# A change to a kernel

A Trainium2 kernel in raw Bass. Each change is traced through the code before it is run; then its result is given, and at the end why.

## The inputs

From the reference program:

~~~python
D_MODEL = 1024
BATCH = 1
SEQ = 256
DEPTH = 1
CHUNK = 64
EPS = 1e-6
RWKV_HEAD = 64
RWKV_HEADS = 8
RWKV_WIDTH = RWKV_HEADS * RWKV_HEAD
DECAY_LORA = 64
ICLR_LORA = 64
GATE_LORA = 128
GN_EPS = 64e-5
MLSTM_HEADS = 4
MLSTM_DK = 64
MLSTM_DV = 128
MLSTM_QK = MLSTM_HEADS * MLSTM_DK
MLSTM_WIDTH = MLSTM_HEADS * MLSTM_DV
CONV_WIDTH = 4
GATE_SOFTCAP = 15.0
MIX_WIDTH = RWKV_WIDTH + MLSTM_WIDTH
RWKV_COLS = 3 * RWKV_WIDTH + DECAY_LORA + ICLR_LORA + GATE_LORA
MLSTM_COLS = 2 * MLSTM_QK + 2 * MLSTM_WIDTH + 2 * MLSTM_HEADS
IN_COLS = RWKV_COLS + MLSTM_COLS
N_GROUPS = 4
EXPERTS_PER_GROUP = 8
N_EXPERTS = N_GROUPS * EXPERTS_PER_GROUP
TOP_K = 2
D_EXPERT = 256
DEPTH_2 = 2
N_EVEN = (DEPTH_2 + 1) // 2
N_ODD = DEPTH_2 // 2
GLA_HEADS = 4
GLA_DK = 64
GLA_DV = 128
GLA_RANK = 16
GLA_TAU = 16.0
GLA_CHUNK = 64
GLA_QK = GLA_HEADS * GLA_DK
GLA_V = GLA_HEADS * GLA_DV
SWA_HEADS = 8
SWA_KV_HEADS = 2
SWA_HEAD_DIM = 64
SWA_GROUP = SWA_HEADS // SWA_KV_HEADS
WINDOW = 128
def setup_inputs(seed=0):
    out = dict(first_inputs(seed))
    for name, value in second_inputs(seed + 1).items():
        if name != "x":
            out[name + "_2"] = value
    return out
def setup_inputs(seed=0):
    import zlib
    import numpy as np
    out = dict(_drawn_inputs(seed))
    spreads = {}
    factors = {'ada_b': 4.535,
     'mix_norm_w': 8.0,
     'rwkv_w_up': 25.304,
     'rwkv_k_k': 200.0,
     'rwkv_k_a': 4.478,
     'rwkv_gn_w': 64.0,
     'rwkv_gn_b': 200.0,
     'mlstm_conv_b': 200.0,
     'mlstm_i_b': 64.0,
     'mlstm_hn_w': 64.0,
     'ffn_norm_w': 34.528,
     'moe_b_group': 64.0,
     'moe_b_router': 64.0,
     'final_norm_w': 2.718,
     'gla_b_gate_2': 8.0,
     'gla_norm_w_2': 23.933,
     'attn_sinks_2': 200.0,
     'rwkv_w0': 8.0,
     'mlstm_conv_w': 8.0,
     'mlstm_f_b': 8.0,
     'ada_b_2': 2.956,
     'rel_bias_2': 20.594,
     'pool_scale_2': 5.947}
    for name, (base, spread) in spreads.items():
        noise = np.random.default_rng([zlib.crc32(name.encode()), seed]).standard_normal(out[name].shape)
        drawn = base * np.exp(spread * noise) if base else spread * noise
        out[name] = __import__('jax').numpy.asarray(drawn.astype(out[name].dtype))
    for name, factor in factors.items():
        out[name] = (out[name] * factor).astype(out[name].dtype)
    return out
~~~

## The kernel

This version passes the check below. Parts that the changes do not touch are left out, as marked.

~~~python
from contextlib import ExitStack
import concourse.bass as bass
from concourse import mybir
F32 = mybir.dt.float32
BF16 = mybir.dt.bfloat16
F32R = mybir.dt.float32r
I32 = mybir.dt.int32
ALU = mybir.AluOpType
ACT = mybir.ActivationFunctionType
AX_X = mybir.AxisListType.X
P = 128
D = 1024
SEQ = 256
TT = SEQ // P
KT = D // P
CH = 64
# ... lines 17 to 23 left out
FE = 256
SLOT = 2048
RING = 8
# ... lines 27 to 30 left out
CAPQ = P // QE
ITEMS = [("main", 0), ("main", 1), ("over", 0), ("main", 2), ("main", 3), ("over", 1), ("main", 4), ("main", 5),
         ("over", 2), ("main", 6), ("over", 3), ("main", 7)]
NI = len(ITEMS)
# ... lines 35 to 40 stand in the diff
GLA_H, GLA_DV = 4, 128
SWA_H = 8
N_BUCKETS, MAX_DIST, WINDOW = 32, 128, 128
# ... lines 44 to 51 stand in the diff
    "w.col1": 8, "w.col2": 9, "w.col3": 10, "w.col4": 11, "w.col5": 12, "w.col6": 13, "r.u": 2, "r.sqrt": 3,
    "r.sig": 11, "r.gtok": 12, "r.exp": 15, "r.pad": 19, "r.tok": 21, "i.a": 40, "o.hT0": 4, "o.hT1": 8,
    "q.sq0": 1, "q.sq1": 2, "q.a": 6, "e.lgt": 1, "e.expg": 2, "e.expd": 3, "f.sq0": 1, "bn.sq0": 1, "f.sq1": 2, "bn.sq1":
    2, "bn.a": 6, "bg.glr": 1, "bg.zb": 3, "bg.ln": 6, "bg.exp": 8, "bg.pad": 10, "bg.ket": 11, "bp.a": 13,
    "bs.hi0": 1, "bs.hi1": 2, "bs.exp0": 3, "bs.hi2": 6, "bs.exp1": 8, "bs.pt": 12, "bs.hi3": 13, "bo.hT": 4,
    "l0.sq0": 1, "l0.sq1": 2, "l0.a": 6, "pn.sq0": 1, "pn.sq1": 2, "pn.a": 6, "l1.sq0": 1, "l1.sq1": 2,
    "l1.a": 6, "z.sq0": 1, "z.sq1": 2, "n.ss0": 1, "n.ss1": 2, "n.xn0": 3, "n.xn1": 4, "n.mod": 7, "n.vh": 9,
    "n.v": 11, "w.prmc": 1, "w.gb": 2, "w.pre": 2, "m.conv": 16, "m.rows": 23, "m.z": 32, "m.pt": 38, "m.ss":
    48, "m.s": 50, "w.shift": 23, "r.sq": 2, "w.mod": 27, "r.kmod": 6, "r.scan": 10, "r.pend": 13, "r.bh": 14,
    "r.bend": 15, "r.q": 18, "r.bon": 19, "i.done": 56, "y.sub0": 3, "y.var0": 6, "y.done0": 9, "y.sub1": 12,
    "y.var1": 15, "y.done1": 18, "o.gate": 1, "o.x0": 5, "q.ss0": 1, "q.xn0": 2, "o.x1": 9, "q.ss1": 3,
    "q.xn1": 4, "q.mod": 4, "q.vh": 6, "q.v": 8, "e.lgt": 1, "e.g": 4, "e.d": 22, "e.cw": 31, "e.mk": 32, "e.pick": 52, "e.rk": 57, "f.mod": 2, "f.x0": 6,
    "f.ss0": 7, "f.n0": 8, "f.x1": 12, "bn.ss0": 1, "f.ss1": 13, "bn.xn0": 2, "f.n1": 14, "f.own1": 18, "bn.ss1": 3,
    "bn.xn1": 4, "bn.mod": 4, "bn.vh": 6, "bn.v": 8, "bg.scan": 4, "bg.kt": 6, "bg.kend": 8, "bg.at": 10,
    "bg.state": 22, "bg.ss": 26, "bg.y": 31, "bs.sub0": 6, "bs.sub1": 14, "bs.den": 18, "bs.y": 21, "bo.lo":
    4, "bo.len": 5, "bo.x0": 9, "l0.ss0": 1, "l0.xn0": 2, "bo.x1": 13, "l0.ss1": 3, "l0.xn1": 4, "l0.mod": 4,
    "l0.vh": 6, "l0.v": 8, "l0.x0": 12, "pn.ss0": 1, "pn.xn0": 2, "l0.x1": 16, "pn.ss1": 3, "pn.xn1": 4,
# ... lines 69 to 72 left out
    "e.lgt": 1, "e.rt": 2, "e.rank": 3, "bn.t": 4, "bg.lr": 1, "bg.z": 2, "bg.at0": 3, "bg.tr": 5, "bg.ds": 6, "bg.o": 7, "bs.s0": 1,
    "bs.pt0": 7, "bs.o": 13, "l0.t": 4, "pn.t": 4, "pp.mm": 4, "l1.t": 4,
}
class Counter:
    def __init__(self, eng, sem, n=0):
        self.eng, self.sem, self.n = eng, sem, n
    def link(self, ins):
        self.n += 1
        ins.then_inc(self.sem, 1)
        self.eng.wait_ge(self.sem, self.n)
# ... lines 83 to 85 left out
    def at(self, name):
        assert STEP[name] == self.n, (name, self.n)
def program(nc, A, out):
    ctx = ExitStack()
    with ctx:
# ... lines 91 to 94 left out
        ps = ctx.enter_context(nc.psum_tensor("ps", [P, 8, 512], F32))
# ... lines 96 to 105 left out
        macc, macc_r = sb_twice("macc", [P, 3, D])
        gate1, gate1_r = sb_twice("gate1", [P, 2, D])
        KB = 256
        arena, arena_r = sb_twice("arena", [P, 91 * KB])
        def area(kb, words):
            return arena[:, int(kb * KB):int(kb * KB) + words]
# ... lines 112 to 162 left out
        rowp = macc[:, 0:2, :].rearrange("p v n -> p (v n)")[:, 0:1536].rearrange("p (i n) -> p i n", i=3)
        gate_b = sb("gate_b", [36, 2])
        bon = sb("bon", [P, TT, 8])
        mrow = arena[0:64, 14 * KB:20 * KB].rearrange("p (i t) -> p i t", i=6)
        sel4 = arena[0:4, 20 * KB:22 * KB].rearrange("p (h n) -> p h n", h=4)
        v = {s: sem("v_" + s) for s in "c n w m r i s p y o q e f bn bp bg bs bo l0 pn pp l1 z".split()}
        a = {s: sem("a_" + s) for s in "c n w m r i s o q e f bn bp bg bs bo l0 pn l1 z".split()}
        g = {s: sem("g_" + s) for s in "c n m r y q f bn bp bg l0 pn pp l1 z".split()}
        t = {s: sem("t_" + s) for s in "n w m r i o q e bn bg bs bo l0 pn pp l1".split()}
        ring_in = [sem(f"ring_in{i}") for i in range(RING)]
# ... lines 173 to 183 left out
        lw, cum, av, pcum, pinv, kn, kx, sq, kmod, bh, kh, bend, kend, rkp = (tmp(i) for i in range(14))
# ... lines 185 to 203 left out
        iota = area(36.5, P)
        rx = area(10, 512)
# ... lines 206 to 218 stand in the diff
        mod2 = early[:, 256:320].rearrange("p (m n) -> p m n", m=4)
        norm2_c = prm_c[:, 56:88].rearrange("p (m n) -> p m n", m=4)
# ... lines 221 to 231 left out
        gv_row = [macc[:, 1, 512:1024], area(12, 512), macc[:, 1, 512:1024], macc[:, 0, 0:512], macc[:, 0, 512:1024],
                  macc[:, 1, 0:512]]
        sink_b = area(37.75, 8)
        w_glr = area(38.5, KT * 16).rearrange("p (t n) -> p t n", t=KT)
        w_gg = arena[0:16, 39 * KB:40 * KB]
# ... lines 237 to 241 left out
        glr_t = arena[0:16, 17 * KB:18 * KB]
        swm = area(18, 64)
        f2 = lambda kb: area(kb, 512).rearrange("p (i t) -> p i t", i=2)
        zb, az, nb2, eb, enb, kend2 = (f2(kb) for kb in (40, 42, 44, 46, 48, 50))
        ket = area(52, 512).rearrange("p (a n) -> p a n", a=TT)
        at = area(54, 1024).rearrange("p (a h t) -> p a h t", a=TT, h=4)
# ... lines 248 to 256 left out
        hots = arena[0:64, 30 * KB:30 * KB + 384]
        rel_sb = arena[0:64, 32 * KB:32 * KB + 8]
        ebc = arena[0:SWA_H, 34 * KB:34 * KB + 384]
        y2 = macc[:, 0:2, :]
# ... lines 261 to 263 left out
        pa = area(9, 8 * 272).rearrange("p (k t) -> p k t", k=KT)
        pb_ = area(40, 6 * 272).rearrange("p (k t) -> p k t", k=6)
# ... lines 266 to 272 stand in the diff
        psc_b = area(72, 1024)
        frl = area(16, 1024).rearrange("p (a n) -> p a n", a=TT)
        fact, fact_hi, fact_lo = macc[:, 0, :], macc_r[:, 1, :], macc_r[:, 2, :]
        fact = fact.rearrange("p (a n) -> p a n", a=TT)
        fact_hi, fact_lo = (x.rearrange("p (a f n) -> p a f n", a=TT, f=4) for x in (fact_hi, fact_lo))
        mlp_hi = [area_r(kb, SLOT) for kb in (0, 8, 40, 48, 56, 64, 72, 80)]
# ... lines 279 to 284 left out
        rt_in, par2_in, bias_out, bias_in, nrm_in, pool_in = (
            sem(n) for n in ("rt_in", "par2_in", "bias_out", "bias_in", "nrm_in", "pool_in"))
        t_gv, a_gv, t_gather, t_gu, t_turn, t_dn, t_scatter, t_fin, a_hg, a_silu, a_y, v_sel, v_act, v_hg, v_turn, v_ye, v_ada2, v_fin = (
            sem(n) for n in ("t_gv", "a_gv", "t_gather", "t_gu", "t_turn", "t_dn", "t_scatter", "t_fin", "a_hg", "a_silu", "a_y", "v_sel", "v_act",
                             "v_hg", "v_turn", "v_ye", "v_ada2", "v_fin"))
        ring2 = [sem(f"ring2_{i}") for i in range(RING)]
        t_bin, t_bout, hot_in = (sem(n) for n in ("t_bin", "t_bout", "hot_in"))
        mlp_in = ring2
        ring2_n = [16 * len(range(i, 13, RING)) for i in range(RING)]
# ... lines 294 to 298 left out
        scratch_d = nc.dram_tensor("bias_rows", (SWA_H, P * 384), F32, kind="Internal").ap()
        in2_cols = [0, 256, 512, 768, 1024, 1280, 1552, 1808, 2064]
        stream2 = [("in", c0) for c0 in in2_cols] + [("out", q) for q in range(4)]
        ones2 = arena[0:4, 86 * KB:87 * KB]
# ... lines 303 to 311 left out
        def bank_of(step, gi):
            return (4 * step + gi) % 8
        def bank4(step, gi):
            return ps[:, bank_of(step, gi), :].rearrange("p (h s) -> p h s", h=4)
# ... lines 316 to 371 left out
        def loaded(eng, key):
            eng.wait_ge(ring_in[place[key] % RING], 16 * (place[key] // RING + 1))
# ... lines 374 to 386 left out
        def a_norm(act, st, shift, scale, after=None, between=None, meanwhile=None, out=hT, hi=None):
# ... lines 388 to 395 left out
        def a_norm_out(act, c, st, shift, scale, meanwhile=None, out=hT, hi=None):
# ... lines 397 to 399 left out
            for k in (2, 3, 6, 7):
                act.wait_ge(t[st], k // 2 + 1)
                c.link(nc.scalar.activation(out[:, k, :], ps[:, k // 2, 256 * (k % 2):256 * (k % 2) + 256], ACT.Identity,
                                            bias=shift[:, k:k + 1], scale=scale[:, k:k + 1]))
# ... lines 404 to 426 left out
        def v_residual_norm(dve, c, st, gate, base, ready, nst, shift, scale, mod=None, out=hT):
# ... lines 428 to 453 left out
        def window_sum(c, eng, dst, src, k0, k1, w):
            rows = lambda buf: buf[:, k0 - (2 if buf is pb_ else 0):k1 - (2 if buf is pb_ else 0)]
# ... lines 456 to 459 left out
        def lengthen(c, eng, gi, buf):
            head = sums_of(gi, buf)[:, :, 0:16]
            c.link(eng.tensor_tensor(head, head, short[:, gi, :].unsqueeze(1).to_broadcast([P, 2, 16]), ALU.mult))
# ... lines 463 to 469 left out
        def trailing(eng, lo, x, hi):
            return eng.tensor_tensor(lo, x, hi.bitcast(F32), ALU.subtract)
        def t_norm(pe, st, after=None, between=None):
# ... lines 473 to 493 left out
        def moe_place(c):
            return gu_w[:, c] if c < 4 else down_w[:, c - 4]
        def main_in(sp, q, c):
# ... lines 497 to 499 left out
            sp.dma_start(moe_place(c), src[:, :, h, :]).then_inc(moe_in[c], 16)
        def over_rows_in(pool, o, c):
            w, h = moe_rows(c)
# ... lines 503 to 509 stand in the diff
            kind, n = ITEMS[i]
            if kind == "main":
                pe.wait_ge(moe_in[c], len(range(c, len(stream), RING)) * 16 + 16 * (n + 1))
# ... lines 513 to 520 stand in the diff
            m, vec, q = GV[n // 4] + (n % 4,)
            if n >= 3:
                sp.wait_ge(t_gv, n - (2 if n < 13 or 19 <= n < 22 else 3 if n < 19 else 1))
            sp.dma_start(gv_home[n].rearrange("p (t n) -> p t n", t=2),
                         A["ada_w_2"].rearrange("l j (p t) n -> (l j) p t n", t=8)
                         [m, :, 2 * q:2 * q + 2, vec * D:(vec + 1) * D]).then_inc(gv_in[n % 4], 16)
        def sp_moe(sp):
            sp.wait_ge(v["e"], STEP["e.rk"])
            for i in range(1, NI):
                kind, q = ITEMS[i]
                if kind == "main":
# ... lines 532 to 534 left out
        def sp_tail(sp):
# ... lines 536 to 541 left out
            for q in (0, 1, 3, 2):
                if q == 2:
                    sp.wait_ge(t_gv, 16)
# ... lines 545 to 554 left out
            sp.wait_ge(g["y"], STEP["y.free"])
# ... lines 556 to 559 left out
            sp.dma_start(nrm_b, A["final_norm_w"].rearrange("(o n) -> o n", o=1).to_broadcast([P, D])).then_inc(nrm_in, 16)
            sp.wait_ge(g["y"], STEP["y.const"])
            sp.dma_start(sink_b, A["attn_sinks_2"].to_broadcast([P, SWA_H])).then_inc(par2_in, 16)
            sp.dma_start(w_glr[:, :, :], A["attn_w_in_2"][0].rearrange("(t p) n -> p t n", t=8)[:, :, 1536:1552]
                         ).then_inc(par2_in, 16)
            sp.dma_start(w_gg, A["gla_w_gate_2"][0]).then_inc(par2_in, 16)
            sp.wait_ge(t["o"], STEP["o.t"])
            sp.dma_start(ggn, A["gla_norm_w_2"].to_broadcast([P, GLA_DV])).then_inc(par2_in, 16)
# ... lines 568 to 571 left out
            for c in (0, 1):
                main_in(sp, 0, c)
            for n in (22, 23):
# ... lines 575 to 590 stand in the diff
        def mod1_piece(n):
# ... lines 592 to 600 stand in the diff
            else:
                sp.wait_ge(v_ada2, n - 3)
            sp.dma_start(mod1_slot[n % 4], A["ada_w_2"][0, 1].rearrange("(p t) n -> p t n", t=8)
                         [:, k, vec * D:(vec + 1) * D]).then_inc(mod1_done[n % 4], 16)
# ... lines 605 to 611 stand in the diff
                elif i % 4 == 0:
                    sp.wait_ge(t_gu, 2 * NI - 1 + i // 4)
                if i == RING:
                    sp.wait_ge(t_dn, 2 * NI)
# ... lines 616 to 618 left out
                if kind == "in":
                    sp.dma_start(ring[:, i % RING, :].rearrange("p (t n) -> p t n", t=8),
                                 A["attn_w_in_2"][0].rearrange("(t p) n -> p t n", t=8)[:, :, c0:c0 + 256]
                                 ).then_inc(ring2[i % RING], 16)
                else:
                    sp.dma_start(ring[:, i % RING, :].rearrange("p (t n) -> p t n", t=2),
# ... lines 625 to 630 stand in the diff
            sp_mlp(sp, 0)
            sp.wait_ge(t_fd, 16)
            sp.dma_start(poolw[:, :, :, :], A["pool_w_2"][0].rearrange("g (r p) n -> p g r n", p=P)).then_inc(pool_in, 16)
            sp.dma_start(psc_b, A["pool_scale_2"].to_broadcast([P, D])).then_inc(pool_in, 16)
# ... lines 635 to 637 left out
            sp.wait_ge(t_fin, FIN[3, 0])
            sp.dma_start(gate2[:, 0, :], A["final_norm_w_2"].rearrange("(o n) -> o n", o=1).to_broadcast([P, D])).then_inc(nrm_in, 16)
# ... lines 640 to 649 left out
        def w2_in(eng, layer, m, j, r):
            s_ = 4 * (j % 2) + 2 + r
            eng.dma_start(ring[:, s_, :].rearrange("p (f n) -> p f n", f=2),
# ... lines 653 to 667 left out
        def _(sp):
# ... lines 669 to 671 left out
            for i, (kind, n) in enumerate(stream):
                if i >= RING:
# ... lines 674 to 679 left out
                if kind == "ada":
                    vec, q = n // 4, n % 4
                    src = A["ada_w"][0].rearrange("(p t) n -> p t n", t=8)[:, 2 * q:2 * q + 2, vec * D:(vec + 1) * D]
                    sp.dma_start(dst.rearrange("p (t n) -> p t n", t=2), src).then_inc(ring_in[i % RING], 16)
                else:
                    src = A["w_in"][0].rearrange("(p t) n -> p t n", t=8)[:, :, 256 * n:256 * n + 256]
                    sp.dma_start(dst.rearrange("p (t n) -> p t n", t=8), src).then_inc(ring_in[i % RING], 16)
# ... lines 687 to 700 left out
        def mod3_piece(pool, n):
# ... lines 702 to 704 left out
            pool.dma_start(mod3_slot[n % 2], A["ada_w_2"][1, 1].rearrange("(p t) n -> p t n", t=8)
                           [:, k, vec * D + 512 * h:vec * D + 512 * h + 512]).then_inc(mod3_in[n % 2], 16)
        @block.gpsimd
        def _(pool):
# ... lines 709 to 747 left out
            pool.dma_start(gate1[:, 0, :], A["ada_b"][:, 2 * D:3 * D].to_broadcast([P, D])).then_inc(par_in, 16)
            pool.dma_start(gate1[:, 1, :], A["ada_b"][:, 5 * D:6 * D].to_broadcast([P, D])).then_inc(par_in, 16)
# ... lines 750 to 781 left out
            c.at("m.rs")
# ... lines 783 to 792 left out
            c.at("r.zero")
# ... lines 794 to 799 left out
            c.link(nc.gpsimd.tensor_tensor(kh[:, :, :], kmod[:, :, :], pinv[:, :, :], ALU.mult))
            c.at("r.kh")
            pool.wait_ge(v["r"], STEP["r.pend"])
            c.link(nc.gpsimd.tensor_tensor(chunk(kend), chunk(kh), to_end(), ALU.mult))
            c.at("r.kend")
            c = Counter(pool, g["y"])
            for tt in range(TT):
# ... lines 807 to 809 left out
                c.at(f"y.rs{tt}")
# ... lines 811 to 813 left out
            c.at("y.free")
# ... lines 815 to 821 left out
            c.link(nc.gpsimd.tensor_copy(kf, ki[:, 128:212]))
            c.link(nc.gpsimd.memset(lg_t, 0.0))
# ... lines 824 to 833 stand in the diff
                        moe_free(pool, i, n)
                        over_rows_in(pool, o, n)
            cf, cn = Counter(pool, g["f"]), Counter(pool, g["bn"])
            for tt in range(TT):
                g_rstd(pool, cf, "f", tt)
                g_rstd(pool, cn, "bn", tt)
# ... lines 840 to 845 stand in the diff
            c.at("bp.zero")
            c.link(nc.gpsimd.iota(pcnti, pattern=[[1, 16]], base=1, channel_multiplier=0))
# ... lines 848 to 850 left out
            c.at("bp.len")
# ... lines 852 to 854 left out
            c.at("bg.rs")
            for q in range(3):
                pool.wait_ge(a["bs"], STEP[f"bs.hi{q}"])
                c.link(trailing(nc.gpsimd, ring_lo[:, (9 + q) % RING, :], ring[:, (9 + q) % RING, :], out_hi[q]))
            c.at("bg.lo")
            g_norm(pool, "l0")
# ... lines 861 to 867 left out
            c.at("pp.zero")
# ... lines 869 to 881 left out
        def a_mlp_loop(act, layer):
            def squares(m, j, tt, first=False):
# ... lines 884 to 887 left out
                if not first:
# ... lines 889 to 917 left out
        def a_hT_hi(act, st, hi, half):
            act.wait_ge(v[st], STEP[st + (".vh", ".v")[half]])
# ... lines 920 to 963 left out
        def v_chunk(dve, layer, m, j, first=False, last=False, pieces=()):
# ... lines 965 to 1049 left out
        def _(act):
# ... lines 1051 to 1119 left out
            def a_row(j):
                act.wait_ge(t_gv, 4 * j + 4)
                nc.scalar.copy(gv_row[j], ps[:, gv_bank[j], :]).then_inc(a_gv, 1)
# ... lines 1123 to 1131 left out
            for i in range(4):
                o = (i % 2) * 256
                c.link(nc.scalar.activation(av[:, i, :], ps[:, 2 + i // 2, o:o + 256], ACT.Sigmoid,
                                            bias=a0_c[:, i:i + 1]))
# ... lines 1136 to 1147 left out
            act.wait_ge(g["r"], STEP["r.kh"])
# ... lines 1149 to 1183 left out
            act.wait_ge(g["y"], STEP["y.const"])
# ... lines 1185 to 1194 left out
            def gathered(p, part):
                act.wait_ge(t_gather, 4 * p + 2 * part + 1)
                for i in range(2):
                    k = 4 * part + i
                    ins = nc.scalar.activation(hT[:, k, :], ps[:, 6, 256 * i:256 * i + 256], ACT.Identity,
                                               bias=mod_c[:, 2, k:k + 1], scale=mod_c[:, 3, k:k + 1])
# ... lines 1201 to 1203 left out
            for i in range(NI):
                act.wait_ge(t_gu, 2 * i + 2)
                if i:
                    act.wait_ge(v_act, i)
                nc.scalar.activation(gact, ps[:, 4 + i % 2, 0:FE], ACT.Silu).then_inc(a_silu, 1)
# ... lines 1209 to 1214 left out
                nc.scalar.copy(y_e[:, 0:512], ps[:, 6, :]).then_inc(a_y, 1)
# ... lines 1216 to 1223 left out
            act.wait_ge(v["bn"], STEP["bn.v"])
            act.wait_ge(g["bp"], STEP["bp.zero"])
# ... lines 1226 to 1269 left out
            for i in range(4, 9):
                if i == 6:
                    act.wait_ge(t_fin, FIN[1, 2])
# ... lines 1273 to 1275 left out
            def out_hi_copy(q):
                act.wait_ge(ring2[(9 + q) % RING], 32)
# ... lines 1278 to 1309 left out
            a_norm(act, "l0", *mod_of[1], after="bo", between=lambda: w1_first(0, t_bout, 4),
                   meanwhile=lambda: a_w1_hi(act, 0, 0, 0, (1,)), hi=gT_hi)
            a_mlp_loop(act, 0)
            a_norm(act, "pn", *mod_of[2], after="l0", out=hp_tok)
# ... lines 1314 to 1321 left out
        def _(dve):
            def ada_slot(n):
# ... lines 1324 to 1326 left out
                acc = macc[:, vec % 3, :]
# ... lines 1328 to 1337 left out
            def finished(m, part, bank):
                dve.wait_ge(t_fin, FIN[m, part])
# ... lines 1340 to 1346 stand in the diff
                    nc.vector.tensor_copy(gate2[:, m, 512 * (part - 1):512 * part], ps[:, bank, :]).then_inc(v_fin, 1)
            c = Counter(dve, v["c"])
# ... lines 1349 to 1441 left out
            dve.wait_ge(g["m"], STEP["m.rs"])
# ... lines 1443 to 1500 left out
            dve.wait_ge(t_gv, 12)
# ... lines 1502 to 1524 left out
            dve.wait_ge(g["r"], STEP["r.zero"])
# ... lines 1526 to 1564 left out
            for tt in range(TT):
# ... lines 1566 to 1578 left out
                dve.wait_ge(g["y"], STEP[f"y.rs{tt}"])
# ... lines 1580 to 1589 left out
            v_residual_norm(dve, c, "o", gate1[:, 0, :], 4, lambda j: dve.wait_ge(t_out, j + 1),
# ... lines 1591 to 1596 left out
            dve.wait_ge(g["y"], STEP["y.const"])
# ... lines 1598 to 1640 left out
            chosen, slot_no, over, hit = (rx[:, 64 * i:64 * i + 64].rearrange("p (a e) -> p a e", a=TT) for i in range(4))
# ... lines 1642 to 1646 left out
            dve.wait_ge(g["y"], STEP["y.const"])
# ... lines 1648 to 1659 left out
            c.link(nc.vector.tensor_tensor(slot_no, rank, over, ALU.add))
            c.link(nc.vector.tensor_tensor(slot_no, slot_no, e2(k_e), ALU.add))
            c.link(nc.vector.tensor_tensor(slot_no, slot_no, chosen, ALU.mult))
            first = small[:, 4:6]
            second = small[:, 6:8]
            c.link(nc.vector.tensor_reduce(first, slot_no, AX_X, ALU.max))
            c.link(nc.vector.tensor_reduce(total, slot_no, AX_X, ALU.add))
            c.link(nc.vector.tensor_tensor(second, total, first, ALU.subtract))
            for i, at_ in enumerate((first, second)):
# ... lines 1669 to 1674 left out
            def selection(i):
                kind, q = ITEMS[i]
                q += QUADS if kind == "over" else 0
                s = Counter(dve, v_sel, 4 * i)
                half = slice(P * (i % 2), P * (i % 2) + P)
# ... lines 1680 to 1683 left out
                s.link(nc.vector.tensor_tensor(picked[:, :, half], both[:, 0:2], both[:, 2:4], ALU.add))
# ... lines 1685 to 1687 left out
                s.link(nc.vector.tensor_tensor(sel_w[i % 4][:, :, :], both[:, 0:2], both[:, 2:4], ALU.add))
# ... lines 1689 to 1697 left out
            before = r_over[:, :].rearrange("p (b e) -> p b e", b=16)
            c.link(nc.vector.tensor_tensor(before, upto.unsqueeze(1).to_broadcast([P, 16, NE]),
                                           iota[:, 0:16].unsqueeze(2).to_broadcast([P, 16, NE]), ALU.is_le))
            c.link(nc.vector.tensor_reduce(owner[:, 0:16], before, AX_X, ALU.add))
            c.link(nc.vector.tensor_scalar(owner[:, 0:16], owner[:, 0:16], 2.0 * P, k_p, ALU.mult, ALU.add))
# ... lines 1703 to 1709 stand in the diff
                if i < NI - 2:
                    selection(i + 2)
# ... lines 1712 to 1714 left out
                nc.vector.tensor_tensor(act_e, ps[:, 4 + i % 2, FE:2 * FE], gact, ALU.mult).then_inc(v_act, 1)
                turned_in = i % 2 and i < NI - 1
# ... lines 1717 to 1722 left out
                dve.wait_ge(t_dn, 2 * i + 2)
                if i:
# ... lines 1725 to 1730 stand in the diff
            def mod_own(c, m):
                c.link(nc.vector.tensor_tensor(mod2[:, m, 0:16], mod2[:, m, 0:16],
                                               adab2_c[:, m, :], ALU.add))
# ... lines 1734 to 1740 stand in the diff
                dve.wait_ge(g["f"], STEP[f"f.rstd{tt}"])
                c.link(nc.vector.scalar_tensor_tensor(x_sb[:, tt, :], x_sb[:, tt, :], small[:, tt:tt + 1], nrm_b,
                                                      ALU.mult, ALU.mult))
                c.at(f"f.n{tt}")
            cn = Counter(dve, v["bn"])
            experts_of = lambda j: dve.wait_ge(t_scatter, NI)
            v_residual(dve, c, "f", gate1[:, 1, :], 0, 0, experts_of)
# ... lines 1748 to 1750 left out
            v_residual(dve, c, "f", gate1[:, 1, :], 0, 1, experts_of)
            v_mean(dve, cn, "bn", 0)
            v_mean(dve, c, "f", 1)
            v_xn(dve, cn, "bn", 0)
            final(1)
            v_mean(dve, cn, "bn", 1)
            v_xn(dve, cn, "bn", 1)
            v_norm_out(dve, cn, "bn", *mod_of[0])
# ... lines 1759 to 1770 left out
            dve.wait_ge(a["bp"], 2)
# ... lines 1772 to 1777 left out
            c.at("bg.kend")
            for n in range(11, 17):
                mod1_step(dve, n)
            for part in (1, 2):
                finished(1, part, 3 + part)
            dve.wait_ge(g["bp"], STEP["bp.len"])
# ... lines 1784 to 1791 left out
            dve.wait_ge(g["bp"], STEP["bp.zero"])
# ... lines 1793 to 1800 left out
            for i in (4, 5):
                dve.wait_ge(a["bp"], i + 1)
# ... lines 1803 to 1811 left out
            dve.wait_ge(g["bg"], STEP["bg.rs"])
# ... lines 1813 to 1854 left out
            c.link(trailing(nc.vector, ring_lo[:, 12 % RING, :], ring[:, 12 % RING, :], out_hi[3]))
# ... lines 1856 to 1866 left out
            c.at("bo.lo")
            dve.wait_ge(g["bp"], STEP["bp.len"])
            c.link(nc.vector.reciprocal(short[:, :, :], short[:, :, :]))
            c.at("bo.len")
            v_residual_norm(dve, c, "bo", gate2[:, 0, :], 4, lambda j: dve.wait_ge(t_bout, j + 1), "l0", *mod_of[1],
# ... lines 1872 to 1877 stand in the diff
            v_residual_norm(dve, c, "l0", gate2[:, 1, :], 0, lambda j: dve.wait_ge(t_fd, 15 + j // 2), "pn", *mod_of[2],
                            out=hp_tok)
            c = Counter(dve, v["pp"])
            dve.wait_ge(a["pn"], STEP["pn.a"])
            dve.wait_ge(g["pp"], STEP["pp.zero"])
# ... lines 1883 to 1894 left out
            finished(3, 0, 0)
            finished(3, 1, 1)
            finished(3, 2, 2)
# ... lines 1898 to 1901 left out
            c.link(nc.vector.tensor_tensor(gate2[:, 2, :], gate2[:, 2, :], psc_b, ALU.mult))
            v_residual_norm(dve, c, "pp", gate2[:, 2, :], 4, lambda j: dve.wait_ge(t["pp"], j + 1), "l1", *mod_of[3],
# ... lines 1904 to 1910 left out
            for tt in range(TT):
                v_residual(dve, c, "l1", gate2[:, 3, :], 0, tt, lambda j: dve.wait_ge(t_fd, 31 + j // 2))
                v_mean(dve, cz, "z", tt)
                dve.wait_ge(g["z"], STEP[f"z.rstd{tt}"])
                cz.link(nc.vector.scalar_tensor_tensor(x_sb[:, tt, :], x_sb[:, tt, :], small[:, tt:tt + 1], gate2[:, 0, :],
# ... lines 1916 to 1918 left out
        def _(pe):
# ... lines 1920 to 1923 left out
            t_columns(macc[:, 0, :], ps[:, 6, :]).then_inc(t_ada, 1)
            t_norm(pe, "n")
            pe.wait_ge(v_ada, 16)
            t_columns(macc[:, 1, :], ps[:, 7, :]).then_inc(t_ada, 1)
# ... lines 1928 to 1964 left out
            pe.wait_ge(v["m"], STEP["m.rows"])
# ... lines 1966 to 2007 left out
            def gv(n):
# ... lines 2009 to 2016 left out
                ins.then_inc(t_gv, 1)
            def gv_columns(j, o):
                pe.wait_ge(a_gv, j + 1)
                for b in range(4):
                    ins = nc.tensor.matmul(o[:, b:b + 5:4], gv_row[j][:, P * b:P * b + P], sel_b[:, :, 0], start=True, stop=True)
                return ins
            def gv_gate(j, h, bank):
                pe.wait_ge(a_gv, j + 1)
                nc.tensor.matmul(ps[:, bank, :], sel_b[:, h, :], gv_row[j], start=True, stop=True).then_inc(t_fin, 1)
# ... lines 2026 to 2069 left out
            gv_columns(1, ps[:, 0, 72:80]).then_inc(t_fin, 1)
            for n in (10, 11):
                gv(n)
            pe.wait_ge(g["r"], STEP["r.kend"])
# ... lines 2074 to 2077 left out
            pe.wait_ge(a_gv, 3)
            pe.wait_ge(v_fin, 1 + FIN[0, 0])
            for step, (kind, lhs, rhs, need_a, need_v, free) in enumerate(INV_T):
                if step == 1:
                    pe.wait_ge(a["r"], STEP["r.tok"])
                for gi in range(4):
# ... lines 2084 to 2088 left out
                    if free is not None:
                        pe.wait_ge({"a": a, "v": v}[free[0]]["i"], 4 * free[1] + gi + 1)
# ... lines 2091 to 2128 left out
            pe.wait_ge(g["r"], STEP["r.zero"])
            for ch in range(NC):
                r0, tt = CH * (ch % 2), ch // 2
                rows, toks = slice(r0, r0 + CH), slice(CH * ch, CH * ch + CH)
# ... lines 2133 to 2164 left out
            pe.wait_ge(a_gv, 4)
# ... lines 2166 to 2171 left out
            for j in range(4):
# ... lines 2173 to 2175 left out
                if j == 2:
                    pe.wait_ge(v["o"], STEP["o.gate"])
# ... lines 2178 to 2192 left out
            for k in range(KT):
                rows = slice(64 * (k % 2), 64 * (k % 2) + 36)
                ins = nc.tensor.matmul(ps[rows, 7, 0:256], w_rt[:, k, :], hT[:, k, :], start=k < 2, stop=k >= KT - 2,
# ... lines 2196 to 2200 left out
            pe.wait_ge(g["y"], STEP["y.const"])
# ... lines 2202 to 2214 left out
                ins = nc.tensor.matmul(ps[:, 7, o:o + 32], ones[:, :], chosen[:, 0:32], start=False, stop=True)
            c.mark(ins)
# ... lines 2217 to 2228 stand in the diff
                    pe.wait_ge(a_hg, 2 * p + 1)
                    pe.wait_ge(v_hg, 2 * p + 1)
                elif p:
# ... lines 2232 to 2240 left out
            def gate_up(i, half):
                for c_ in (2 * half, 2 * half + 1):
                    moe_landed(pe, i, c_)
# ... lines 2244 to 2256 stand in the diff
            def turn(i):
                pe.wait_ge(v_act, i + 1)
                pe.wait_ge(v_sel, 4 * i + 4)
                for f in range(2):
                    nc.tensor.transpose(ps[:, 4 + i % 2, P * f:P * f + P], act_e[:, f::2], ident[:, :])
                for tt in range(TT):
                    ins = nc.tensor.transpose(ps[:, 4 + i % 2, 256 + P * tt:256 + P * tt + P], sel_w[i % 4][:, tt, :], ident[:, :])
                ins.then_inc(t_turn, 1)
            def down(i):
                pe.wait_ge(v_turn, i + 1)
                if i % 2 and i < NI - 1:
                    pe.wait_ge(a_hg, i + 3)
                    pe.wait_ge(v_hg, i + 3)
                elif i:
                    pe.wait_ge(a_y, i)
                    pe.wait_ge(v_ye, i)
                for f in range(2):
                    moe_landed(pe, i, 4 + f)
                    for h in range(2):
                        for j in range(QE):
                            rows = slice(CAPQ * j, CAPQ * j + CAPQ)
                            ins = nc.tensor.matmul(ps[rows, 6 + h, :], tb[:, P * f + CAPQ * j:P * f + CAPQ * j + CAPQ],
# ... lines 2279 to 2281 left out
            def scatter(i):
# ... lines 2283 to 2286 left out
                for tt in range(TT):
                    for h in range(2):
                        ins = nc.tensor.matmul(ps[:, 2 * tt + h, :], tb[:, 256 + P * tt:256 + P * tt + P],
                                               y_e[:, 512 * h:512 * h + 512], start=i == 0, stop=i == NI - 1,
                                               skip_group_check=True)
                ins.then_inc(t_scatter, 1)
            def finish(part, bank, accs):
# ... lines 2294 to 2301 left out
                ins.then_inc(t_fin, 1)
            for part in range(2):
                gather(0, part)
            for i, (kind, _) in enumerate(ITEMS):
                over_next = i < NI - 1 and ITEMS[i + 1][0] == "over"
                both_next = i % 2 and i < NI - 1
                if kind == "main":
# ... lines 2309 to 2312 left out
                if both_next:
                    gather(i // 2 + 1, 0)
# ... lines 2315 to 2320 stand in the diff
                if over_next:
                    gate_up(i + 1, 1)
            scatter(NI - 1)
# ... lines 2324 to 2330 stand in the diff
                    pe.wait_ge(a["bp"], i - 1)
                if i in (6, 7):
                    pe.wait_ge(v["bp"], i - 5)
                bank = bin_bank(i)
                w = ring[:, i % RING, :].rearrange("p (t n) -> p t n", t=8)
                for j in range(2):
                    for k in range(KT):
# ... lines 2338 to 2340 left out
                        elif i < 8:
# ... lines 2342 to 2373 left out
            pe.wait_ge(v["bg"], STEP["bg.kend"])
# ... lines 2375 to 2383 left out
            for ch in range(NC - 1):
                rows, tt = slice(CH * (ch % 2), CH * (ch % 2) + CH), ch // 2
# ... lines 2386 to 2409 left out
            pe.wait_ge(a["bp"], STEP["bp.a"])
# ... lines 2411 to 2449 left out
            pe.wait_ge(g["bg"], STEP["bg.lo"])
# ... lines 2451 to 2491 left out
def distance_buckets():
    import numpy as np
    half = N_BUCKETS // 2
# ... lines 2495 to 2505 left out
    arrays, A = {}, {}
# ... lines 2507 to 2509 left out
        A[name] = nc.dram_tensor(f"in_{name}_dram", a.shape, _mybir.dt.from_np(a.dtype), kind="ExternalInput").ap()
# ... lines 2511 to 2514 left out
~~~

## The check

Each version is built for the chip and then run in the instruction-level simulator with its race detector on. The run must end, and the outputs must be finite and agree with the reference within bounds. A version can fail by a data race, a semaphore race, a deadlock, NaN or inf, wrong values, a read of memory that it has not written, or a refusal by the build. The simulator fills memory that was never written with NaN and refuses most reads of bytes that still belong to an earlier tile.

## Change 1, to the kernel above

~~~diff
--- before.py
+++ after.py
@@ -35,6 +35,8 @@
 GV = [(0, 0), (0, 1), (0, 2), (2, 0), (2, 1), (2, 2)]
 ADA1, ADA3 = 24, 72
 N_PIECES = 48
+LAST_BEFORE = {kind: [max([j for j in range(i) if ITEMS[j][0] == kind], default=-1) for i in range(NI)]
+               for kind in ("main", "over")}
 FIN = {key: i + 1 for i, key in enumerate([(0, 0), (2, 0), (0, 1), (0, 2), (2, 1), (2, 2), (1, 1), (1, 2), (1, 0),
                                            (3, 0), (3, 1), (3, 2)])}
 FF_SLOTS = 4
@@ -44,8 +46,8 @@
 BIG = -1e30
 STEP = {
     "c.ident": 7, "c.zeros": 21, "n.rstd0": 1, "n.rstd1": 2, "c.masks": 44, "m.rs": 1, "r.zero": 5, "r.rkp":
-    7, "r.kh": 8, "r.kend": 9, "y.rs0": 1, "y.rs1": 2, "y.free": 4, "y.const": 14, "y.gate": 15, "q.rstd0": 1, "q.rstd1": 2, "f.rstd0": 1,
-    "bn.rstd0": 1, "f.rstd1": 2, "bn.rstd1": 2, "bp.zero": 3, "bp.len": 9, "bg.rs": 1, "bg.lo": 4, "l0.rstd0":
+    7, "r.kh": 8, "r.kend": 9, "y.rs0": 1, "y.rs1": 2, "y.free": 4, "y.const": 14, "q.rstd0": 1, "q.rstd1": 2, "f.rstd0": 1,
+    "bn.rstd0": 1, "f.rstd1": 2, "bn.rstd1": 2, "bp.zero": 4, "bp.len": 10, "bg.rs": 1, "bg.lo": 4, "l0.rstd0":
     1, "l0.rstd1": 2, "pn.rstd0": 1, "pn.rstd1": 2, "pp.zero": 3, "pp.g": 8, "l1.rstd0": 1, "l1.rstd1": 2,
     "z.rstd0": 1, "z.rstd1": 2, "c.sig": 1, "n.sq0": 1, "n.sq1": 2, "n.a": 6, "w.col7": 1, "w.col8": 2,
     "m.lf": 4, "w.col9": 3, "m.sig": 5, "w.col10": 4, "w.col11": 5, "m.exp": 7, "w.col12": 6, "w.col0": 7,
@@ -206,13 +208,14 @@
         r_over = area(14, 512)
         a12, w12 = pick[:, 0:48].rearrange("p (i q) -> p i q", q=12), pick[:, 48:52]
         idx = pick_i[:, :].rearrange("p (h b) -> p h b", h=2)
-        sel_w = [area(kb, 256).rearrange("p (a s) -> p a s", a=TT) for kb in (16, 17, 18, 19)]
+        sel_w = [macc[:, 2, 256 * i:256 * i + 256].rearrange("p (a s) -> p a s", a=TT) for i in range(4)]
         picked = area(48, 512).rearrange("p (a s) -> p a s", a=TT)
         both = dtmp[:, :].rearrange("p (i s) -> p i s", i=4)
         act_e = area(90, FE)
         tb, gact = gate1[:, 0, 0:512], gate1[:, 0, 512:768]
         lg_t, r_sel = area(14, 256), area(15, 36)
-        y_e = area(40, D)
+        y_e = macc[:, 0, :]
+        over_gu = [(0, 16), (4, 32), (8, 40), (12, 44)]
         gu_w = ring[:, :, :].rearrange("p s n -> p (s n)").rearrange("p (c e n) -> p c e n", c=4, e=QE)
         down_w = area(58, 2 * QE * D).rearrange("p (c e n) -> p c e n", c=2, e=QE)
         gate2 = area(20, 4 * D).rearrange("p (m n) -> p m n", m=4)
@@ -266,7 +269,7 @@
         short = area(36.5, 64).rearrange("p (g t) -> p g t", g=4)
         pcnt, pcnti = area(56, 16), area(56.5, 16).bitcast(mybir.dt.int32)
         mod3_acc = [wup[:, :, :].rearrange("p j n -> p (j n)"), gate2[:, 0, :], gate2[:, 3, :]]
-        mod1_slot = [macc[:, 0, :], macc[:, 1, :], gate1[:, 0, :], gate1[:, 1, :]]
+        mod1_slot = [macc[:, 1, :], macc[:, 0, :], gate1[:, 0, :], gate1[:, 1, :]]
         mod1_acc = [macc[:, 2, :], wup[:, :, :].rearrange("p j n -> p (j n)"), area(8, D)]
         mod3_slot = [dtmp[:, :], area(88, 512)]
         poolw = area(64, 2048).rearrange("p (g r n) -> p g r n", g=4, r=2)
@@ -503,7 +506,8 @@
             rows = w.rearrange("e (p h t) n -> (e p h) (t n)", p=P, h=2) if c < 4 else w.rearrange("e f n -> (e f) n")
             for b in range(QE):
                 n = QE * o + b
-                pool.indirect_dma_start(out=moe_place(c)[:, b, :], out_offset=None, in_=rows,
+                home = area(over_gu[b][c], D) if c < 2 else moe_place(c)[:, b, :]
+                pool.indirect_dma_start(out=home, out_offset=None, in_=rows,
                                         in_offset=bass.IndirectOffsetOnAxis(ap=idx[:, h, n:n + 1], axis=0),
                                         bounds_check=NE * 2 * P - 1, oob_is_err=False).then_inc(over_in[c // 2], 16)
         def moe_landed(pe, i, c):
@@ -513,8 +517,12 @@
             else:
                 pe.wait_ge(over_in[c // 2], 32 * QE * (n + 1))
         def moe_free(eng, i, c):
-            if c < 4:
-                eng.wait_ge(t_gu, 2 * (i - 1) + 1 + c // 2)
+            if c < 2:
+                before = LAST_BEFORE[ITEMS[i][0]][i]
+                if before >= 0:
+                    eng.wait_ge(t_gu, 2 * before + 1)
+            elif c < 4:
+                eng.wait_ge(t_gu, 2 * (i - 1) + 2)
             else:
                 eng.wait_ge(t_dn, 2 * (i - 1) + 1 + c - 4)
         def gv_chunk(sp, n):
@@ -575,16 +583,11 @@
                 gv_chunk(sp, n)
             main_in(sp, 0, 5)
             sp.wait_ge(t_gv, 24)
-            for m in range(4):
+            for m in range(3):
                 bias = A["ada_b_2"][m // 2, m % 2:m % 2 + 1, 2 * D:3 * D]
-                if m < 3:
-                    sp.dma_start(gate2[:, m, :], bias.to_broadcast([P, D])).then_inc(par2_in, 16)
-                else:
-                    sp.wait_ge(g["y"], STEP["y.gate"])
-                    sp.dma_start(gate2[0:1, m, :], bias).then_inc(par2_in, 16)
+                sp.dma_start(gate2[:, m, :], bias.to_broadcast([P, D])).then_inc(par2_in, 16)
             sp_moe(sp)
             mod1_in(sp, 0)
-            mod1_in(sp, 1)
             sp_block2(sp)
         mod1_done = gv_in
         mod1_base = [b + 96 for b in gv_base]
@@ -592,9 +595,9 @@
             return (2, 0, 1)[n // 8], n % 8
         def mod1_in(sp, n):
             vec, k = mod1_piece(n)
-            if n < 2:
+            if n == 0:
                 sp.wait_ge(t_fin, FIN[2, 2])
-            elif n == 2:
+            elif n < 3:
                 sp.wait_ge(t_scatter, NI)
             elif n == 3:
                 sp.wait_ge(v["f"], STEP["f.x1"])
@@ -605,7 +608,7 @@
         def sp_block2(sp):
             for i, (kind, c0) in enumerate(stream2):
                 if i >= RING:
-                    first = 2 if i == RING else 4 * (i - RING) + 4
+                    first = 1 if i == RING else 4 * (i - RING) + 4
                     for n in range(first, min(4 * (i - RING) + 8, 24)):
                         mod1_in(sp, n)
                     sp.wait_ge(t_bin, i - RING + 1)
@@ -625,6 +628,8 @@
                                  A["attn_w_out_2"][0].rearrange("(t p) n -> p t n", t=8)[:, 2 * c0:2 * c0 + 2, :]
                                  ).then_inc(ring2[i % RING], 16)
             sp.wait_ge(t_bin, 9)
+            sp.wait_ge(g["bp"], STEP["bp.zero"])
+            sp.dma_start(gate2[0:1, 3, :], A["ada_b_2"][1, 1:2, 2 * D:3 * D]).then_inc(par2_in, 16)
             first_chunks_in(sp, 0, (0, 5, 6, 7))
             sp.wait_ge(t_bout, 4)
             first_chunks_in(sp, 0, (1, 2, 3, 4))
@@ -824,10 +829,9 @@
             c.link(nc.gpsimd.tensor_tensor(r_sel, ident[:, 0:36], ident[:, 64:100], ALU.add))
             c.at("y.const")
             g_norm(pool, "q")
+            pool.wait_ge(v["e"], STEP["e.rk"])
             pool.wait_ge(t_gv, 24)
-            c.link(nc.gpsimd.memset(gate2[:, 3, :], 0.0))
-            c.at("y.gate")
-            pool.wait_ge(v["e"], STEP["e.rk"])
+            c.link(nc.gpsimd.memset(area(0, 4 * D), 0.0))
             for i, (kind, o) in enumerate(ITEMS):
                 if kind == "over":
                     for n in range(6):
@@ -840,6 +844,7 @@
             c = Counter(pool, g["bp"])
             pool.wait_ge(v["bn"], STEP["bn.v"])
             pool.wait_ge(t["bn"], STEP["bn.t"])
+            c.link(nc.gpsimd.memset(gate2[:, 3, :], 0.0))
             c.link(nc.gpsimd.memset(ktz[:, :, :], 0.0))
             c.link(nc.gpsimd.memset(kz[:, :, :, :], 0.0))
             c.link(nc.gpsimd.memset(sg_state[:, :, :, :], 0.0))
@@ -1340,7 +1345,7 @@
                 if part == 0:
                     nc.vector.tensor_copy(mod2[:, m, :], ps[:, bank, 64:80] if m == 0 else ps[:, bank, 0:16]).then_inc(v_fin, 1)
                 elif m < 3:
-                    dve.wait_ge(par2_in, 16 * 8)
+                    dve.wait_ge(par2_in, 16 * 7)
                     gv = gate2[:, m, 512 * (part - 1):512 * part]
                     nc.vector.tensor_tensor(gv, gv, ps[:, bank, :], ALU.add).then_inc(v_fin, 1)
                 else:
@@ -1703,7 +1708,6 @@
             c.link(nc.vector.tensor_scalar(owner[:, 16:32], owner[:, 0:16], 1.0, None, ALU.add))
             c.link(nc.vector.tensor_copy(pick_i[:, :], owner))
             c.at("e.rk")
-            finished(2, 0, 4)
             for part in range(2):
                 gathered(0, part)
             for i in range(NI):
@@ -1725,6 +1729,7 @@
                     dve.wait_ge(t_scatter, i)
                 nc.vector.tensor_copy(y_e[:, 512:1024], ps[:, 7, :]).then_inc(v_ye, 1)
                 if i == 0:
+                    finished(2, 0, 5)
                     for n, (m, part) in enumerate(((0, 1), (0, 2), (2, 1), (2, 2))):
                         finished(m, part, n)
             c = Counter(dve, v["f"])
@@ -1734,7 +1739,7 @@
                 c.link(nc.vector.scalar_tensor_tensor(mod2[:, m, 8:16], mod2[:, m, 8:16], 1.0, norm2_c[:, m, :],
                                                       ALU.add, ALU.mult))
             dve.wait_ge(v_fin, 1 + FIN[2, 0])
-            dve.wait_ge(par2_in, 16 * 8)
+            dve.wait_ge(par2_in, 16 * 7)
             mod_own(c, 0)
             c.at("f.mod")
             def final(tt):
@@ -1872,6 +1877,7 @@
                             mod=lambda _: v_w1_lo(dve, 0, 0, 0, (0,)))
             v_hT_lo(dve, "l0", gT_hi, 0)
             v_w1_lo(dve, 0, 0, 0, (1,))
+            dve.wait_ge(par2_in, 16 * 8)
             v_mlp_mod3(dve)
             dve.wait_ge(v_ada2, ADA3)
             c = Counter(dve, v["l0"], STEP["l0.v"])
@@ -2217,12 +2223,6 @@
             c.at("e.rank")
             for n in (22, 23):
                 gv(n)
-            gv_columns(3, ps[:, 4, 0:8])
-            gv_columns(4, ps[:, 4, 8:16]).then_inc(t_fin, 1)
-            for h in range(2):
-                gv_gate(2, h, h)
-            for h in range(2):
-                gv_gate(5, h, 2 + h)
             def gather(p, part):
                 pe.wait_ge(v_sel, 8 * p + 6)
                 if part:
@@ -2244,13 +2244,19 @@
                 pe.wait_ge(a_hg, 2 * (i // 2) + half + 1)
                 pe.wait_ge(v_hg, 2 * (i // 2) + half + 1)
                 if i == 0:
+                    pe.wait_ge(a_gv, 5)
+                elif i == 1:
                     pe.wait_ge(v_fin, 1 + FIN[2, 0])
-                elif half == 0 and i > 1:
+                elif half == 0:
                     pe.wait_ge(v_turn, i - 1)
                 for k in range(4 * half, 4 * half + 4):
                     for j in range(QE):
                         rows = slice(CAPQ * j, CAPQ * j + CAPQ)
-                        w = gu_w[:, 2 * half:2 * half + 2, j, FE * (k % 4):FE * (k % 4) + FE]
+                        if half == 0 and ITEMS[i][0] == "over":
+                            kb, step = over_gu[j][0], over_gu[j][1] - over_gu[j][0]
+                            w = area(kb, 2 * step * KB).rearrange("p (i n) -> p i n", i=2)[:, :, FE * k:FE * k + FE]
+                        else:
+                            w = gu_w[:, 2 * half:2 * half + 2, j, FE * (k % 4):FE * (k % 4) + FE]
                         ins = nc.tensor.matmul(ps[rows, 4 + i % 2, :].rearrange("p (i n) -> p i n", i=2), hT[:, k, P * (i % 2) + CAPQ * j:P * (i % 2) + CAPQ * j + CAPQ], w,
                                                start=k == 0, stop=k == KT - 1, skip_group_check=True)
                 ins.then_inc(t_gu, 1)
@@ -2315,6 +2321,13 @@
                 turn(i)
                 if both_next:
                     gather(i // 2 + 1, 1)
+                if i == 0:
+                    gv_columns(3, ps[:, 5, 0:8])
+                    gv_columns(4, ps[:, 5, 8:16]).then_inc(t_fin, 1)
+                    for h in range(2):
+                        gv_gate(2, h, h)
+                    for h in range(2):
+                        gv_gate(5, h, 2 + h)
                 if over_next:
                     gate_up(i + 1, 0)
                 down(i)
@@ -2324,7 +2337,7 @@
             t_norm(pe, "bn", after="f")
             pe.wait_ge(v["bn"], STEP["bn.v"])
             pe.wait_ge(a["bn"], STEP["bn.a"])
-            pe.wait_ge(par2_in, 16 * 8)
+            pe.wait_ge(par2_in, 16 * 7)
             def projection(i):
                 pe.wait_ge(ring2[i % RING], 16 * (i // RING + 1))
                 if i >= 2:
~~~

### Trace

1. Hunks in order.
 - `LAST_BEFORE`: a table of the previous item of each kind.
 - `STEP`: `y.gate` removed, `bp.zero` 3→4, `bp.len` 9→10.
 - Homes: `sel_w` to `macc[:, 2]`, `y_e` to `macc[:, 0]`, `over_gu` at KB 0–20, 32–36, 40–48.
 - `mod1_slot` 0 and 1 swapped.
 - `over_rows_in`: chunks 0 and 1 of over items go to `over_gu`. `moe_free`: new waits for c<2.
 - SP: the gate2 row 3 load moves from before `sp_moe` to `sp_block2`; `mod1_in(1)` moves after `t_scatter`.
 - Pool: memset of `area(0, 4*D)`; memset of `gate2[:, 3]` moved to the `bp` counter.
 - DVE: `par2_in` 8→7 twice, one new wait at 8, `finished(2,0,·)` moved to i==0 with bank 5.
 - PE: gate columns and rows moved behind `turn(0)`, bank 4→5; `gate_up` reads `over_gu`.

2. Layout in KB units (256 words). `D` words are 4 KB units. `over_gu` = [(0,16),(4,32),(8,40),(12,44)]: b=0 at 0–4 and 16–20; b=1 at 4–8 and 32–36; b=2 at 8–12 and 40–44; b=3 at 12–16 and 44–48. `gate2 = area(20, 4*D)` spans 20–36, so row 3 is 32–36, the home of chunk 1 for b=1. This is why the gate2 row 3 load moved. `picked` is 48–50, `down_w` 58–90 (2·4·1024 = 8192 words = 32 units), `act_e` 90. None overlaps.

3. Old tenants of 0–16: `rx = area(10,512)` (10–12), `r_over` 14–16, `lg_t` 14, `gv_row` at 12–14. `chosen`, `slot_no`, `over`, `hit` live in `rx`; `owner` reads `before` in `r_over`. Pool waits `v["e"] >= e.rk`, after which DVE has linked `pick_i`. Does `selection(i)` still read `rx`? It is shown using `picked`, `both`, `sel_w`; its inputs at lines 1680–1683 are left out, but `a12, w12` are views of `pick` and replace them. `gv_row[1]` at 12–14 is used by `gv_columns(1, ...)`, before `t_gv` 24 in PE order.

4. `gv_row[3..5]` are `macc[:,0,0:512]`, `macc[:,0,512:1024]`, `macc[:,1,0:512]`, and `gv_row[2]` is `macc[:,1,512:1024]`. `y_e` is now `macc[:, 0, :]`. The gate matmuls now run after `turn(0)`: `gv_columns(3)` and `gv_columns(4)` read `gv_row[3]`, `gv_row[4]`. ACT writes `y_e[:, 0:512]` for item 0 after a `t_dn` increment of `down(0)`, which PE issues after the gate matmuls. Matmuls complete in program order, so the reads are over. DVE's half waits `t_dn, 2*i + 2`. This closes.

5. `gv_home` and `sel_w`: `macc[:, 2]` must be free at `selection(0)`. Earlier `sel_w` sat in 16–20. Who uses `macc[:, 2]` then? `macc` rows serve the ada accumulation, `rowp` and `y2 = macc[:, 0:2, :]`; row 2 is next named by `mod1_acc[0] = macc[:, 2, :]`. `mod1_step` on DVE writes it; the first printed calls come after the item loop. The last `turn(i)` read of `sel_w` precedes `t_scatter`. Any `mod1_step` within the MoE loop would be on left-out lines; none is printed, and `v_residual` with `experts_of` waits `t_scatter, NI` first.

6. `mod1_slot[0]` is now `macc[:, 1, :]`. `mod1_in(0)` waits `t_fin >= FIN[2,2]` = 6, the last `gv_gate(5, ...)`, which reads `gv_row[5]` in `macc[:, 1, 0:512]`; `gv_gate(2)` came earlier. `mod1_slot[1]` is `macc[:, 0]`, i.e. `y_e`; `mod1_in(1)` waits `t_scatter, NI`, after all reads of `y_e`. In `sp_block2`, `first = 1 if i == RING` issues pieces 1..7. Nothing is issued twice: 0 before, 1 on from there. The order of pieces and `gv_in[n % 4]` semaphores is unchanged.

7. `FIN` order: (0,0)=1, (2,0)=2, (0,1)=3, (0,2)=4, (2,1)=5, (2,2)=6. PE: `gv_columns(4)` increments to 2, `gv_gate(2,0)` 3, `gv_gate(2,1)` 4, then 5 and 6. DVE at i==0 calls `finished(2,0,5)` then (0,1),(0,2),(2,1),(2,2) on banks 0–3. Matches.

8. Bank 5 use. `turn(0)` transposes into bank 4; `gate_up(0)` used bank 4. `gate_up(1)` uses bank 5 and for i==1 waits `v_fin >= 1 + FIN[2,0]` = 3. Does `v_fin` count 3 at `finished(2,0)`? The earlier formula on the same line used the same value, so the count is one ahead (`pe.wait_ge(v_fin, 1 + FIN[0, 0])`) and the order of `v_fin` increments is unchanged.

9. The deadlock question: does DVE reach `finished(2,0,5)` without needing `gate_up(1)`? DVE iteration 0: `selection(2)`, a multiply after `t_gu` 2, the turn copy (`v_turn` 1), `dve.wait_ge(t_dn, 2)`, the `y_e` copy, then `finished(2,0,5)`. PE at i=0: `turn(0)`, gates, `over_next` for i=0? ITEMS[1] is ("main",1), so false; then `down(0)`. `down(0)` waits `v_turn` 1. Then i=1: `gate_up(1,0)` waits `v_fin` 3, given by DVE after `t_dn` 2. No cycle, unless a scatter line lies between; `scatter` of i−1 printed nowhere in i=0, and it writes banks 0–3, for which the previous order needed `v_fin` too on a left-out line.

10. Banks 0–3 against `gather`: gather uses bank 6 and a neighbour, and at i=0 `both_next` is false. `ps[:, 7]` held the ranks. Gates into banks 0–3 after `turn(0)` and before the first `scatter(0)`, which starts with `start=i == 0`. The wait inside `scatter` is left out (lines 2283–2286); in the older order DVE's `finished` calls sat at the same place, so that wait is needed as before.

11. `gate_up(0)` now waits `a_gv, 5`. Bank 4 reuse: `gv_bank` for the chunks may include 4; ACT copies `gv_row[j]` from it. `a_gv` 6 copies exist, and `a_gv >= 5` covers only j ≤ 4. If `gv_bank[5]` is 4, the wait on `a_gv` alone does not order an ACT read before the PE writes; if it is 5, `gv_columns(3)` into bank 5 needs copy 5. `gv_gate(5,..)` waits `a_gv` 6, but `gv_columns(3)` only 4 and `gv_columns(4)` only 5. ACT order is what matters: `a_row(5)` precedes its Silu if it is placed before the item loop, and `turn(0)` waits `v_act` 1, which follows Silu. In that order bank 5 is safe. `gv_bank` is not printed; an alternation 4, 5 would put j=4 in bank 4, matching the wait of 5.

12. `over_rows_in` indirect copies with `bounds_check` and `oob_is_err=False` skip rows, so unwritten homes would hold NaN. The `area(0, 4*D)` memset zeroes 0–16 only. Chunk 1 homes 16–20, 32–36, 40–48 are not zeroed. Can an index fall out of bounds? `owner` counts experts with `upto` <= slot and reaches 32 for a spare slot, so the row is at least 32·256 > `NE * 2 * P - 1` and is skipped. The home then holds stale bytes. For b=0..3 these must be finite. Earlier, `y_e`, gate2 row 3 and `sel_w` had been written there; now neither does. Other earlier tensors of that arena have their addresses on left-out lines; `gv_home` is also unprinted. Nothing printed shows an unwritten byte, so no finding rests here, though it is the weakest point.

13. Over weights, loop by hand. Item 2 (over 0): `LAST_BEFORE["over"][2]` = −1, no `t_gu` wait; Pool waited `e.rk` and `t_gv` 24. Item 5: before = 2, waits `t_gu` 5, the first half of item 2. Item 10: before = 8, waits 17. Main item 3: before = 1, waits `t_gu` 3, ring chunks 0 and 1 last read by `gate_up(1,0)`. Item 11: before = 9, waits 19. Chunks 2 and 3 wait `2*(i-1)+2`, as before. `over_in[0]` reaches 32·4·(n+1) only when both chunks of item n landed, since n+1 is issued after `gate_up(n,0)`.

14. View in `gate_up`: b=1 gives step 28, `area(4, 56*KB)` split in two: starts 4 and 32. b=3: step 32, 12 and 44, ending at 76 < 91. The slice `FE*k`, k = 0..3, stays in 1024 words. Correct.

15. `bp` counter: one memset added before `bp.zero` makes 4, and `bp.len` 10. It waits `bn.v`, after DVE's `t_scatter, NI`, so the over weights at 32–36 have been read. SP waits `bp.zero`, then loads row 0. DVE waits `par2_in` 128 before `v_mlp_mod3`. Total loads: `sink_b`, `w_glr`, `w_gg`, `ggn`, three gates = 7, the eighth late. The waits for 112 precede the eighth load, or repeat one DVE already passed.

16. Forecast: every printed ordering closes. The riskiest new access is the skipped-row read in chunk-1 homes of `over_gu`, whose earlier writers are not printed; next is `y_e` over `gv_row[3]` and `gv_row[4]`, closed by the `t_dn` wait behind in-order matmuls. A pass is expected, with NaN from stale homes as the main alternative.

Verdict before the run: it passes the check (chance of passing: 68 in 100).

### Result

The version passed the check. It also gave the right result on a Trainium2 chip.

## Why change 1 passed

A near version failed with a data race:

~~~text
RaceCondition: Single-core race (core 0)
WRITE(arena) without proper synchronization with prior op READ(arena) which is PE instruction #973, but this WRITE is only synchronized with PE instructions through #966. The current op is SDMA packets on SWDGE queue 0 (qPoolDynamic) engines 0,1,2,3,4,5,6,7,8,9,10,11,12,13,14,15 (#23 on engine 0).
Prior Instruction I-5289 :  PE Matmult out=[dt.float32@ps_set+264704:[[4096, 32], [1, 512]]] in=[dt.float32@arena_set+8192:[[23296, 128], [1, 512]], dt.float32@early_set+608:[[1024, 128], [1, 32]]] start_tensor_calc=False stop_tensor_calc=True tile_size=(128, 32) tile_position=(0, 64) 
[cut]
~~~

From that version to this one:

~~~diff
--- before.py
+++ after.py
@@ -831,4 +831,6 @@
             g_norm(pool, "q")
             pool.wait_ge(v["e"], STEP["e.rk"])
+            pool.wait_ge(t_gv, 24)
+            c.link(nc.gpsimd.memset(area(0, 4 * D), 0.0))
             for i, (kind, o) in enumerate(ITEMS):
                 if kind == "over":
@@ -2320,7 +2322,4 @@
                 if both_next:
                     gather(i // 2 + 1, 1)
-                if over_next:
-                    gate_up(i + 1, 0)
-                down(i)
                 if i == 0:
                     gv_columns(3, ps[:, 5, 0:8])
@@ -2330,4 +2329,7 @@
                     for h in range(2):
                         gv_gate(5, h, 2 + h)
+                if over_next:
+                    gate_up(i + 1, 0)
+                down(i)
                 if over_next:
                     gate_up(i + 1, 1)
~~~

The place most easily broken is `home = area(over_gu[b][c], D) if c < 2`: Pool's indirect loads now land in arena ranges that other work has only just left. What keeps it right is `pool.wait_ge(t_gv, 24)` before the item loop, after `pool.wait_ge(v["e"], STEP["e.rk"])`. It counts all 24 `gv` chunks, and matmuls complete in program order per the Trainium skill's TensorE page.

The near version lacked that wait and the memset after it; it also issued the gate matmuls after `down(0)`, a second difference that this message does not concern. Its message names a SWDGE write of `arena` against PE matmul #973, synchronized only through #966. Offsets count elements: 264704 = 64·4096 + 5·512, so the output is partition 64, bank 5; 8192/256 = 32, so the read starts at unit 32. That unit is the `over_gu` home of `b` = 1, `c` = 1. A contiguous 512-wide moving operand fits `gv`, not the two-block view in `gate_up`; the matmul is likely in `gv(22)` or `gv(23)`, which PE issues after `c.at("e.rank")`. `e.rk` orders Pool only behind the rank matmuls; `t_gv` 24 covers the two chunks after them.

The deciding rule, from the message, is that a write must be ordered after earlier reads of the same bytes; the ordering comes from the code. Why the memset was added and why the gate matmuls were moved is not shown by any run.

The trace in hindsight. Step 13 came nearest: it noted that Pool waited on `t_gv` 24, but only as a passing count. No step saw that a late `gv` chunk likely still reads unit 32, the home that wait protects; step 3 listed old tenants of 0–16 only, and step 12 merely called `gv_home` unprinted. 

Steps 4, 9, 10 and 11 lean on left-out lines (ACT's `t_dn` wait, DVE's loop waits, the wait in `scatter`, `gv_bank`). The message's bank 5 output fits step 11's guess, likely for j = 5. The pass settles, for the simulator, step 12's doubt about stale homes at 16–20, 32–36 and 40–48. The chip run gave the right result too.

To carry over. When a DMA is given a new home in reused memory, list every earlier reader of those bytes and check that the issuing queue waits on a count reached only after the last of them, not on an event that precedes some.
